# A change to a kernel

A Trainium2 kernel in raw Bass. Each change is traced through the code before it is run; then its result is given, and at the end why.

## The inputs

From the reference program:

~~~python
D_MODEL = 1024
BATCH = 1
SEQ = 256
DEPTH = 2
GRID_W = 64
CTX_LEN = 256
EPS = 1e-6
CONV_DIM = 512
CONV_WIDTH = 31
MLSTM_HEADS = 4
MLSTM_QK = 64
MLSTM_V = 128
MLSTM_CHUNK = 64
AB_SIZES = (CONV_DIM, CONV_DIM, MLSTM_HEADS * MLSTM_QK, MLSTM_HEADS * MLSTM_QK,
            MLSTM_HEADS * MLSTM_V, MLSTM_HEADS * MLSTM_V, 4 * MLSTM_HEADS)
AB_IN = sum(AB_SIZES)
AB_OUT = CONV_DIM + MLSTM_HEADS * MLSTM_V
MLA_HEADS = 16
MLA_Q_LORA = 512
MLA_KV_LORA = 256
MLA_NOPE = 64
MLA_ROPE = 32
MLA_V = 64
MLA_QK = MLA_NOPE + MLA_ROPE
MLA_IN = MLA_Q_LORA + MLA_KV_LORA + MLA_ROPE
ROPE_BASE = 10000.0
ATTN_BLOCK = 128
FFN_DIM = 2816
FFN_CONV_WIDTH = 3
HEAD_DIM = 64
ROPE_THETA = 10000.0
SWA_HEADS = 16
SWA_KV_HEADS = 4
SWA_WINDOW = 128
SWA_BLOCK = 128
SWA_Q = SWA_HEADS * HEAD_DIM
SWA_KV = SWA_KV_HEADS * HEAD_DIM
SWA_IN = SWA_Q + 2 * SWA_KV
NSA_HEADS = 16
NSA_KV_HEADS = 4
CMP_LEN = 32
CMP_STRIDE = 16
CMP_HIDDEN = 256
SEL_BLOCK = 64
SEL_TOPN = 16
NSA_WINDOW = 512
def setup_inputs(seed=0):
    out = dict(first_inputs(seed))
    for name, value in second_inputs(seed + 1).items():
        if name != "x":
            out[name + "_2"] = value
    return out
def setup_inputs(seed=0):
    import zlib
    import numpy as np
    out = dict(_drawn_inputs(seed))
    spreads = {}
    factors = {'ab_conv_b': 6.993,
     'ab_ln_b': 8.0,
     'ab_head_gain': 3.324,
     'mla_q_norm': 7.595,
     'mla_kv_norm': 4.507,
     'mla_q_gain': 8.0,
     'mla_k_gain': 8.0,
     'ffn_conv_b': 6.928,
     'a_sinks_2': 22.32,
     'b_cmp_pos_k_2': 8.0,
     'b_cmp_pos_v_2': 3.825,
     'b_cmp_k_w1_2': 4.328,
     'b_cmp_k_w2_2': 3.83}
    for name, (base, spread) in spreads.items():
        noise = np.random.default_rng([zlib.crc32(name.encode()), seed]).standard_normal(out[name].shape)
        drawn = base * np.exp(spread * noise) if base else spread * noise
        out[name] = jnp.asarray(drawn.astype(out[name].dtype))
    for name, factor in factors.items():
        out[name] = (out[name] * factor).astype(out[name].dtype)
    return out
~~~

## The kernel

This version passes the check below. Parts that the changes do not touch are left out, as marked.

~~~python
import math
import numpy as np
import concourse.bass as bass
# ... lines 4 to 9 stand in the diff
AX = mybir.AxisListType
P = 128
D = 1024
KD = D // P
T = 256
TT = T // P
NTOK = 2 * T
CONV, TAPS = 512, 31
PAD = (TAPS - 1) // 2
HEADS_M, QK_M, V_M = 4, 64, 128
H_MLA, NOPE, ROPE, V_MLA = 16, 64, 32, 64
QK_MLA = NOPE + ROPE
QL, KVL = 512, 256
FFN = 2816
FC = FFN // P
H2, HD, KV2 = 16, 64, 4
G2 = H2 // KV2
FF2 = 3584
F2 = FF2 // P
NEXP = 8
ADA_CHUNKS = 6 * D // 512
EXTRA = (2 * T - 1) // (P + 1)
CMP_LEN, CMP_STRIDE, CMP_HID = 32, 16, 256
NCMP = (T - CMP_LEN) // CMP_STRIDE + 1
# ... lines 34 to 40 stand in the diff
UPS = SLOT // UNIT
DPS = SLOT // DUNIT
DQ = D // DUNIT
PLAN = [
    ("ada0", 24), ("ab", 11), ("ada1", 24), ("ab_out", 4),
    ("ffn0_up", FC), ("ffn0_down", FC * DQ // DPS),
    ("mla_in", 3), ("mla_uq", 3), ("mla_ukv", 2), ("mla_out", 4),
    ("ffn1_up", FC), ("ffn1_down", FC * DQ // DPS),
    ("swa_in", 6), ("swa_out", 4),
    ("swiglu_up", F2), ("swiglu_down", F2 * DQ // DPS),
    ("nsa_in", 10), ("nsa_cmp", 4), ("nsa_out", 4),
    ("moe", NEXP * (F2 + F2 * DQ // DPS)),
]
BASE = {}
NSLOT = 0
for _name, _count in PLAN:
    BASE[_name] = NSLOT
    NSLOT += _count
TABLE = [
    ("c", 16), ("ada_b", 96), ("conv_w", 4 * TAPS), ("conv_b", 4), ("ln_g", 4), ("ln_b", 4),
    ("head_gain", 4), ("gate_b", 1), ("q_norm", 4), ("kv_norm", 2), ("q_gain", QK_MLA),
    ("k_gain", QK_MLA), ("ffn_cw", 2 * FC * 3), ("ffn_cb", 2 * FC), ("kr_w", KD * ROPE),
    ("ng_w", KD * 48), ("w2k", 2 * P), ("w2v", 2 * HD), ("router", KD * NEXP), ("sinks", H2),
    ("pos_k", LP), ("pos_v", LP), ("ln2_g", 4 * KD), ("ln2_b", 4 * KD),
# ... lines 65 to 79 stand in the diff
        if name not in ctx_sems:
            ctx_sems[name] = nc.alloc_semaphore(name)
        return ctx_sems[name]
# ... lines 83 to 91 stand in the diff
    band_b = nc.alloc_sbuf_tensor("band_b", [P, P], BF16)
    cmpm_b = nc.alloc_sbuf_tensor("cmpm_b", [P, TT * 16], BF16)
    arena = nc.alloc_sbuf_tensor("arena", [P, ARENA], F32)
# ... lines 95 to 100 stand in the diff
        for n in sizes:
            found.append(arena[:, at:at + n])
            at += n
        assert at <= ARENA, at
        return found
    ident = col("ident")
    table_ready, x_ready = sem("table_ready"), sem("x_ready")
    masks_ready, slot_read, out_stored = sem("masks_ready"), sem("slot_read"), sem("out_stored")
    weights_ready = [sem(f"weights_ready_{s}") for s in range(NS)]
    class Steps:
        def __init__(self, eng, name):
            self.eng, self.sem, self.n = eng, sem(name), 0
        def add(self, ins):
            ins.then_inc(self.sem, 1)
            self.n += 1
            return self.n
        def settle(self, n=None):
            self.eng.wait_ge(self.sem, self.n if n is None else n)
    class Slots:
        def __init__(self, pe):
            self.pe, self.n = pe, 0
        def take(self):
            s = self.n % NS
            self.pe.wait_ge(weights_ready[s], 16 * (self.n // NS + 1))
            self.n += 1
            return ring[:, s, :]
    taken = {}
    signals = {}
    class Signals:
        def __init__(self, kind, name, **adds):
            self.kind = kind
            self.base = {k: taken.get((kind, k), 0) for k in adds}
            for k, n in adds.items():
                taken[kind, k] = self.base[k] + n
            signals[name] = self
        def __getitem__(self, key):
            return sem(f"{self.kind}_{key}")
        def wait(self, eng, key, n):
            eng.wait_ge(self[key], self.base[key] + n)
    def slots_read(eng, stage, n):
# ... lines 141 to 146 stand in the diff
            act.eng.wait_ge(table_ready, 16)
            nc.scalar.activation(silu_c[:, :, :], col("c").rearrange("p (k s) -> p k s", k=KD),
# ... lines 149 to 154 stand in the diff
            nc.vector.tensor_copy(cmpm_b[:, :], col("cmp_mask")).then_inc(masks_ready, 1)
        def tensor(pe):
            pe.eng.wait_ge(table_ready, 16)
        return dict(name="start", scalar=scalar, vector=vector, tensor=tensor)
    def ada_row_bank(layer, chunk):
        return chunk % 2 if layer == 0 else 7
    def ada_columns(layer):
        return ps[:, 7, 0:96] if layer == 0 else ps[:, 5, 400:496]
    def ada_products(pe, layer, first, count):
        if first == 0:
            pe.eng.wait_ge(sem("silu_c_ready"), 1)
            if layer == 1:
                pe.eng.wait_ge(sem("mods0_ready"), 1)
        for s in range(first, first + count):
            chunk, half = s // 2, s % 2
            free = chunk - 1 if layer == 0 else chunk
            if half == 0 and free > 0:
                pe.eng.wait_ge(sem(f"ada{layer}_row"), free)
            w = pe.slots.take().rearrange("p (k c) -> p k c", k=4)
            for k in range(4):
                mm = nc.tensor.matmul(ps[0:2, ada_row_bank(layer, chunk), :], silu_c[:, 4 * half + k, :], w[:, k, :],
                                      start=(half == 0 and k == 0), stop=(half == 1 and k == 3))
            mm.then_inc(slot_read, 1)
# ... lines 178 to 194 stand in the diff
        dve.add(nc.vector.tensor_tensor(mods[:, layer, :, :], ada_columns(layer).rearrange("p (j s) -> p j s", s=2),
                                        b.to_broadcast([P, 48, 2]), ALU.add))
        dve.settle()
        v = mods[:, layer, :, :].rearrange("p (a b) s -> p a b s", a=2)[:, :, 8:16, :]
        nc.vector.tensor_scalar(v, v, 1.0, None, ALU.add).then_inc(sem(f"mods{layer}_ready"), 1)
    def ada0():
        def tensor(pe):
            for chunk in range(ADA_CHUNKS):
                ada_products(pe, 0, 2 * chunk, 2)
                if chunk:
                    ada_turns(pe, 0, chunk - 1, 1)
# ... lines 206 to 210 left out
    def modulate(name, layer, c0, shift, after):
        W = NTOK - c0
        G = Signals("norm", name, square=KD, meansq=1, std=1, scaled=KD, h=KD * (2 if c0 == 0 else 1))
        segs = [(0, 0), (T, 1)] if c0 == 0 else [(T, 1)]
        sq, std, rstd, tmp = carve(KD * W, W, W, KD * W)
        sq = sq.rearrange("p (k t) -> p k t", k=KD)
        tmp = tmp.rearrange("p (k t) -> p k t", k=KD)
        def scalar(act):
# ... lines 219 to 222 left out
            G.wait(act.eng, "meansq", 1)
            nc.scalar.activation(std, ps[:, 6, 0:W], ACT.Sqrt, bias=col("eps6")).then_inc(G["std"], 1)
            act.eng.wait_ge(sem(f"mods{layer}_ready"), 1)
            for k in range(KD):
                G.wait(act.eng, "scaled", k + 1)
# ... lines 228 to 232 left out
        def tensor(pe):
            for k in range(KD):
                G.wait(pe.eng, "square", k + 1)
# ... lines 236 to 238 left out
        def vector(dve):
            after(dve.eng)
            G.wait(dve.eng, "std", 1)
# ... lines 242 to 247 left out
    def h_block_ready(pe, name, c0, k):
        signals[name].wait(pe.eng, "h", (k + 1) * (2 if c0 == 0 else 1))
    def mixer0():
# ... lines 251 to 275 left out
        def tensor(pe):
            eng = pe.eng
            for b in range(4):
# ... lines 279 to 287 left out
                mm.then_inc(slot_read, 1)
# ... lines 289 to 291 left out
            mm.then_inc(slot_read, 1)
            for s, banks in enumerate([(5, 6), (0, 1)]):
# ... lines 294 to 300 left out
                mm.then_inc(slot_read, 1)
            eng.wait_ge(sem("conv_in_ready"), 4)
            eng.wait_ge(sem("m_qk_ready"), 2)
            for s in range(2):
# ... lines 305 to 309 left out
                mm.then_inc(slot_read, 1)
# ... lines 311 to 313 left out
            for s, banks in enumerate([(0, 1), (4, 2)]):
# ... lines 315 to 319 left out
                mm.then_inc(slot_read, 1)
# ... lines 321 to 325 left out
            for i in range(2 * HEADS_M):
# ... lines 327 to 332 left out
                if d == 0:
                    if i:
                        eng.wait_ge(sem("m_weights_ready"), i)
                    for j in range(4):
                        t0 = 0 if j < 2 else T
# ... lines 338 to 349 left out
                for t in range(4):
                    src = sources[d][t]
# ... lines 352 to 370 left out
        def scalar(act):
# ... lines 372 to 389 left out
            for t, bank in enumerate((2, 3, 5, 6)):
                nc.scalar.activation(v1[:, t, :, 0:V_M], ps[:, bank, :].rearrange("p (h v) -> p h v", h=HEADS_M),
                                     ACT.Copy).then_inc(sem("m_v_ready"), 1)
# ... lines 393 to 422 left out
            nc.scalar.activation(gi, ps[:, 4, :], ACT.Sqrt, bias=col("eps6")).then_inc(sem("conv_std_ready"), 1)
# ... lines 424 to 430 left out
        def gpsimd(pool):
            signals["mix0_mod"].wait(pool.eng, "h", 2 * KD)
# ... lines 433 to 436 left out
        def vector(dve):
# ... lines 438 to 492 left out
            for i in range(2 * HEADS_M):
# ... lines 494 to 522 left out
                dst = hs if d == 0 else tmp4
# ... lines 524 to 558 left out
    def out_proj(name, plan, c0, ready, layer=None, gate=None, src=None):
        G = Signals("residual", name, x=KD)
        W = NTOK - c0
        src = h if src is None else src
        def tensor(pe):
            ready(pe.eng)
            for s in range(KD // UPS):
                w = units(pe.slots.take())
                for u in range(UPS):
                    for k in range(KD):
                        mm = nc.tensor.matmul(ps[:, s * UPS + u, 0:W], w[:, u, k, :], src[:, k, c0:NTOK],
                                              start=(k == 0), stop=(k == KD - 1))
                mm.then_inc(slot_read, 1)
        def vector(dve):
            for m in range(KD):
                slots_read(dve.eng, plan, m // UPS + 1)
                residual(m, ps[:, m, 0:W], c0, layer, gate, G["x"])
        return dict(name=name, tensor=tensor, vector=vector)
    def residual(m, y, c0, layer, gate, signal):
        if gate is None:
            nc.vector.scalar_tensor_tensor(x[:, m, c0:NTOK], x[:, m, c0:NTOK], ALPHA, y, ALU.mult, ALU.add)\
              .then_inc(signal, 1)
            return
        segs = [(0, 0), (T, 1)] if c0 == 0 else [(T, 1)]
        for t0, s in segs:
            ins = nc.vector.scalar_tensor_tensor(x[:, m, t0:t0 + T], y[:, t0 - c0:t0 - c0 + T],
# ... lines 585 to 595 stand in the diff
        t2 = t2.rearrange("p (b t) -> p b t", b=2)
        cw = col("ffn_cw").rearrange("p (l f w) -> p l f w", l=2, w=3)
# ... lines 598 to 613 stand in the diff
                if q >= 2:
                    R.wait(pe.eng, "x", 2 * (q - 1))
                for f in range(nblk):
                    n = q * nblk + f
                    if n % DPS == 0:
                        w = pe.slots.take().rearrange("p (n m c) -> p n m c", n=DPS, m=2)
                    for m in range(2):
                        mm = nc.tensor.matmul(ps[:, 4 + 2 * (q % 2) + m, 0:W], w[:, n % DPS, m, :], hid[:, f, :],
                                              start=(f == 0), stop=(f == nblk - 1))
# ... lines 623 to 642 stand in the diff
                    dve.add(nc.vector.tensor_scalar(t, g, cw[:, layer, f, 1:2], cb[:, layer, f:f + 1],
                                                    ALU.mult, ALU.add))
                    dve.settle()
                    dve.add(nc.vector.scalar_tensor_tensor(t[:, :, 1:T], g[:, :, 0:T - 1], cw[:, layer, f, 0:1],
                                                           t[:, :, 1:T], ALU.mult, ALU.add))
                    dve.settle()
                    nc.vector.scalar_tensor_tensor(t[:, :, 0:T - 1], g[:, :, 1:T], cw[:, layer, f, 2:3],
                                                   t[:, :, 0:T - 1], ALU.mult, ALU.add)\
                      .then_inc(G["conv"], 1)
                G.wait(dve.eng, "act", f + 1)
                nc.vector.tensor_tensor(hid[:, f, :], t2[:, f % 2, :], ps[:, 2 * (f % 2) + 1, 0:W], ALU.mult)\
                  .then_inc(G["hidden"], 1)
            for q in range(DQ):
                slots_read(dve.eng, f"{name}_down", -(-(q + 1) * nblk // DPS))
                for m in range(2):
                    residual(2 * q + m, ps[:, 4 + 2 * (q % 2) + m, 0:W], c0, layer, gate, R["x"])
        return dict(name=name, tensor=tensor, scalar=scalar, vector=vector)
    def attention(name, n_it, scores, segments, factors, values, exp_scale, before):
        nseg = max(len(segments(i)) for i in range(n_it))
        G = Signals("attention", name, scores=n_it, max=n_it, exp=n_it, probs=n_it, turn=n_it, turned=n_it,
# ... lines 663 to 665 left out
        p = arena[:, base:base + 2 * PW].rearrange("p (b c) -> p b c", b=2)
        pt = arena[:, base + 2 * PW:base + 2 * PW + 2 * 640].rearrange("p (b j t) -> p b j t", b=2, j=5)
        st = arena[:, base + 2 * PW + 1280:base + 2 * PW + 1280 + 64].rearrange("p (b c) -> p b c", b=2)
        def tensor(pe):
            before(pe.eng)
            for step in range(n_it + 2):
                if step < n_it:
                    if step >= 2:
                        G.wait(pe.eng, "exp", step - 1)
                        G.wait(pe.eng, "turned", step - 1)
                    scores(step).then_inc(G["scores"], 1)
                if 1 <= step <= n_it:
                    it = step - 1
                    G.wait(pe.eng, "probs", it + 1)
                    if it >= 2:
                        G.wait(pe.eng, "turned", it - 1)
                    for j, (c, n, _) in enumerate(values(it)):
                        dst = ps[0:n, 4 + it % 2, j * P:(j + 1) * P] if j < 4 else ps[0:n, 2 + it % 2, P:2 * P]
                        mm = nc.tensor.transpose(dst, p[:, it % 2, c:c + n], ident)
                    mm.then_inc(G["turn"], 1)
                if step >= 2:
# ... lines 687 to 689 left out
                    G.wait(pe.eng, "turned", it + 1)
                    if pair >= 2 and head % 2 == 0 and i == 0:
                        G.wait(pe.eng, "pair", pair - 1)
# ... lines 693 to 697 left out
        def scalar(act):
            for step in range(n_it + 2):
                if step < n_it:
                    it = step
                    G.wait(act.eng, "max", it + 1)
                    if it >= 2:
                        G.wait(act.eng, "turn", it - 1)
# ... lines 705 to 715 left out
                if step >= 2:
                    it = step - 2
                    head, i = it // TT, it % TT
                    if head % 2 == 1 and i == TT - 1:
                        G.wait(act.eng, "out", it + 1)
                        nc.scalar.activation(h[:, head // 2, T:NTOK], ps[:, 6 + (head // 2) % 2, 0:T], ACT.Copy)\
                          .then_inc(G["pair"], 1)
        def vector(dve):
            for step in range(n_it + 2):
                if step >= 2:
                    it = step - 2
                    b = it % 2
                    G.wait(dve.eng, "turn", it + 1)
                    if it >= 2:
                        G.wait(dve.eng, "out", it - 1)
# ... lines 731 to 739 left out
                if 1 <= step <= n_it:
                    it = step - 1
                    b = it % 2
                    G.wait(dve.eng, "exp", it + 1)
# ... lines 744 to 754 left out
                if step < n_it:
                    it = step
                    b = it % 2
                    G.wait(dve.eng, "scores", it + 1)
                    segs = segments(it)
                    n = 0
                    while n < len(segs):
                        bank, c0, w, _ = segs[n]
# ... lines 763 to 778 left out
    KT0, QT0, V0 = 0, H_MLA * NTOK, H_MLA * NTOK + H_MLA * T
    ATT_BASE = V0 + 4 * H_MLA * V_MLA
    def mla_proj():
        name = "mla"
        kT = arena[0:QK_MLA, KT0:QT0].rearrange("p (h t) -> p h t", h=H_MLA)
        qT = arena[0:QK_MLA, QT0:V0].rearrange("p (h t) -> p h t", h=H_MLA)
        v = arena[:, V0:ATT_BASE].rearrange("p (t h c) -> p t h c", t=4, h=H_MLA)
        at = ATT_BASE
        w96 = H_MLA * QK_MLA
        tile = arena[:, at:at + w96].rearrange("p (h c) -> p h c", h=H_MLA)
        sq = arena[:, at + w96:at + 2 * w96].rearrange("p (h c) -> p h c", h=H_MLA)
        at += 2 * w96
# ... lines 791 to 804 stand in the diff
            eng = pe.eng
            for s in range(2):
                w = units(pe.slots.take())
                for u in range(UPS):
                    for k in range(KD):
                        if s == 0 and u == 0:
                            h_block_ready(pe, "mla_mod", 0, k)
                        mm = nc.tensor.matmul(ps[:, 2 * s + u, 0:T], w[:, u, k, :], h[:, k, T:NTOK],
                                              start=(k == 0), stop=(k == KD - 1))
                mm.then_inc(slot_read, 1)
            w = units(pe.slots.take())
            for u in range(UPS):
# ... lines 817 to 819 left out
            mm.then_inc(slot_read, 1)
# ... lines 821 to 837 left out
            for n in range(3):
# ... lines 839 to 843 left out
                mm.then_inc(slot_read, 1)
            w0 = pe.slots.take().rearrange("p (n k c) -> p n k c", n=2, k=2)
            w1 = pe.slots.take().rearrange("p (n k c) -> p n k c", n=2, k=2)
            for n, (kind, t) in enumerate(tiles):
                if kind == "k":
                    eng.wait_ge(S("q_raw"), 6)
# ... lines 850 to 852 left out
                    for c in range(4):
# ... lines 854 to 859 left out
                        else:
                            mm.then_inc(slot_read, 1)
# ... lines 862 to 869 left out
        def scalar(act):
# ... lines 871 to 880 left out
            nc.scalar.activation(stk, ps[:, 7, :], ACT.Sqrt, bias=col("eps6")).then_inc(S("stk"), 1)
            eng.wait_ge(S("msq"), 1)
            nc.scalar.activation(stq, ps[:, 6, 0:T], ACT.Sqrt, bias=col("eps6")).then_inc(S("stq"), 1)
            for n in range(3):
                slots_read(eng, "mla_uq", n + 1)
                for t in range(2):
                    nc.scalar.activation(q_raw[:, t, n * 512:(n + 1) * 512], ps[:, 2 * n + t, :], ACT.Copy)\
                      .then_inc(S("q_raw"), 1)
            for n, (kind, t) in enumerate(tiles):
                if n:
                    eng.wait_ge(S("turn"), 4 * n)
                if kind == "q":
                    eng.wait_ge(S("q_raw"), 6)
                    nc.scalar.activation(tile.rearrange("p h c -> p (h c)"), q_raw[:, t, :], ACT.Copy)\
                      .then_inc(S("tile"), 1)
                else:
# ... lines 897 to 901 left out
                    nc.scalar.activation(tile[:, :, NOPE:QK_MLA], kr[:, t:t + 1, :].to_broadcast([P, H_MLA, ROPE]),
                                         ACT.Copy).then_inc(S("tile"), 1)
# ... lines 904 to 917 left out
        def turned_out(eng, unit, n, c):
            kind, t = tiles[n]
            dst = (qT if kind == "q" else kT)[:, 4 * c:4 * c + 4, t * P:(t + 1) * P]
            src = ps[0:QK_MLA, 4 + c, :].rearrange("p (h t) -> p h t", h=4)
            eng.wait_ge(S("turn"), 4 * n + c + 1)
            if unit is nc.scalar:
                if 4 * n + c:
                    eng.wait_ge(S("turned"), 4 * n + c)
                nc.scalar.activation(dst, src, ACT.Copy).then_inc(S("turned"), 1)
            else:
                eng.wait_ge(S("turned"), 4 * n + c)
                nc.vector.tensor_copy(dst, src).then_inc(S("turned"), 1)
# ... lines 930 to 997 left out
    def layer_norm(name, after, which):
        G = Signals("ln", name, mean=1, square=KD, var=1, centred=KD, std=1, scaled=KD, x=KD)
# ... lines 1000 to 1002 left out
        def tensor(pe):
# ... lines 1004 to 1007 left out
            for k in range(KD):
                G.wait(pe.eng, "square", k + 1)
                mm = nc.tensor.matmul(ps[:, 1, 0:T], col("over1024"), sq[:, k, :], start=(k == 0), stop=(k == KD - 1))
            mm.then_inc(G["var"], 1)
        def vector(dve):
            after(dve.eng, KD)
            G.wait(dve.eng, "mean", 1)
# ... lines 1015 to 1017 left out
            G.wait(dve.eng, "std", 1)
            dve.add(nc.vector.reciprocal(rstd, std))
            dve.settle()
            G.wait(dve.eng, "square", KD)
            for k in range(KD):
                nc.vector.tensor_tensor(cen[:, k, :], cen[:, k, :], rstd, ALU.mult).then_inc(G["scaled"], 1)
        def scalar(act):
            for k in range(KD):
                G.wait(act.eng, "centred", k + 1)
                nc.scalar.activation(sq[:, k, :], cen[:, k, :], ACT.Square).then_inc(G["square"], 1)
            G.wait(act.eng, "var", 1)
            nc.scalar.activation(std, ps[:, 1, 0:T], ACT.Sqrt, bias=col("eps5")).then_inc(G["std"], 1)
            g = col("ln2_g").rearrange("p (n k) -> p n k", n=4)
            b = col("ln2_b").rearrange("p (n k) -> p n k", n=4)
            for k in range(KD):
                G.wait(act.eng, "scaled", k + 1)
# ... lines 1034 to 1036 left out
    def swa():
# ... lines 1038 to 1045 left out
        S = lambda s: sem(f"swa_{s}")
# ... lines 1047 to 1049 left out
        def tensor(pe):
            for s in range(5):
# ... lines 1052 to 1054 left out
                for u in range(UPS):
                    for kk in range(KD):
                        if s == 0 and u == 0:
                            signals["ffn1"].wait(pe.eng, "x", kk + 1)
                        mm = nc.tensor.matmul(ps[:, (2 * s + u) % 8, 0:T], w[:, u, kk, :], x[:, kk, T:NTOK],
                                              start=(kk == 0), stop=(kk == KD - 1))
                mm.then_inc(slot_read, 1)
# ... lines 1062 to 1067 left out
            mm.then_inc(slot_read, 1)
            rotate_tensor(pe, name, jobs, lambda n: pe.eng.wait_ge(S("copied"), 10), (4, 5, 6, 7))
        def scalar(act):
            for b in range(10):
                slots_read(act.eng, "swa_in", b // 2 + 1)
                dst = q[:, b, :] if b < 8 else k[:, b - 8, :]
                nc.scalar.activation(dst, ps[:, b % 8, 0:T], ACT.Copy).then_inc(S("copied"), 1)
            slots_read(act.eng, "swa_in", 6)
            for t in range(TT):
                nc.scalar.activation(v[:, t, :], ps[:, 2 + t, 0:T], ACT.Copy).then_inc(S("v"), 1)
        def vector(dve):
            rotate_vector(dve, name, jobs, t1, (4, 5, 6, 7))
        def scores(it):
            head, i = it // TT, it % TT
            half = slice(64 * (head % 2), 64 * (head % 2) + 64)
            W = (i + 1) * P
# ... lines 1084 to 1088 left out
        def before(eng):
# ... lines 1090 to 1099 left out
        for n, (src, plain, rot, dst) in enumerate(jobs):
# ... lines 1101 to 1111 left out
        for n, (src, plain, rot, dst) in enumerate(jobs):
# ... lines 1113 to 1129 left out
    def nsa():
# ... lines 1131 to 1147 left out
        S = lambda s: sem(f"nsa_{s}")
# ... lines 1149 to 1161 left out
        def tensor(pe):
            eng = pe.eng
            for s in range(8):
# ... lines 1165 to 1167 left out
                for u in range(UPS):
                    for k in range(KD):
                        if s == 0 and u == 0:
                            signals["ln2"].wait(eng, "x", k + 1)
                        mm = nc.tensor.matmul(ps[:, (2 * s + u) % 8, 0:T], w[:, u, k, :], x[:, k, T:NTOK],
                                              start=(k == 0), stop=(k == KD - 1))
                mm.then_inc(slot_read, 1)
            eng.wait_ge(S("copied"), 10)
            for s in range(2):
# ... lines 1177 to 1181 left out
                mm.then_inc(slot_read, 1)
# ... lines 1183 to 1190 left out
            for n in range(2):
# ... lines 1192 to 1194 left out
                for m in range(2):
# ... lines 1196 to 1199 left out
                    mm.then_inc(slot_read, 1)
# ... lines 1201 to 1214 left out
        def scalar(act):
            eng = act.eng
            for b in range(16):
                slots_read(eng, "nsa_in", b // 2 + 1)
                dst = q[:, b, :] if b < 8 else kvs[:, (b - 8) // 2, b % 2, :]
                nc.scalar.activation(dst, ps[:, b % 8, 0:T], ACT.Copy).then_inc(S("copied"), 1)
# ... lines 1221 to 1232 left out
            nc.scalar.activation(kcc, ps[:, 3, 0:NB], ACT.Copy).then_inc(S("kcc"), 1)
            eng.wait_ge(S("vcc_done"), 1)
            nc.scalar.activation(vcc[0:NCMP, :, :], ps[0:NCMP, 2, 0:KV2 * HD].rearrange("p (g c) -> p g c", g=KV2),
                                 ACT.Copy).then_inc(S("vcc"), 1)
# ... lines 1237 to 1241 left out
                dve.add(nc.vector.tensor_scalar(gc, gc, col("cmp_valid")[:, t:t + 1], None, ALU.mult))
# ... lines 1243 to 1251 left out
        def scores(it):
# ... lines 1253 to 1255 left out
            W = (i + 1) * P
# ... lines 1257 to 1264 left out
        def segments(it):
            W = (it % TT + 1) * P
# ... lines 1267 to 1272 left out
        def values(it):
            head, i = it // TT, it % TT
            g = head // G2
            W = (i + 1) * P
            vals = [(n * W + j * P, P, v[:, j, n, g * HD:(g + 1) * HD]) for n in range(2) for j in range(i + 1)]
            return vals + [(2 * W, NCMP, vcc[0:NCMP, g, :])]
        def before(eng):
# ... lines 1280 to 1285 left out
    def moe():
# ... lines 1287 to 1292 left out
        x_tok, xc, hid, t1, S_, Sg, GT, y, lg, mx8, ix8, pick, gate, RK, GV, sel, part, sm = carve(
# ... lines 1294 to 1299 left out
        S_ = S_.rearrange("p (t s) -> p t s", t=TT)
# ... lines 1301 to 1305 left out
        gate = gate.rearrange("p (t e) -> p t e", t=TT)
        RK = RK.rearrange("p (t r) -> p t r", t=TT)
        GV = GV.rearrange("p (t r) -> p t r", t=TT)
# ... lines 1309 to 1312 left out
        S = lambda s: sem(f"moe_{s}")
# ... lines 1314 to 1317 left out
        def extra_slots(sync):
            sp = sync.eng
            n = round_count(sp)
            with sp.If(n > NEXP):
                with sp.Fori(NEXP, n) as r:
                    e = sp.value_load(rounds_u[0:1, bass.ds(r - (NEXP - 1), 1)], min_val=0, max_val=NEXP - 1)
                    for i in range(NSL):
                        s = (first + i) % NS
                        sp.wait_ge(slot_read, r * NSL + (first + i + 1 - NS))
                        sp.dma_start(ring[:, s, :],
                                     stream[bass.ds(e * NSL + (first + i), 1), :, :].rearrange("o p c -> (o p) c"))\
                          .then_inc(weights_ready[s], 16)
# ... lines 1330 to 1335 left out
        def tensor(pe):
            eng = pe.eng
            rw = col("router").rearrange("p (k e) -> p k e", k=KD)
            for k in range(KD):
                signals["ln3"].wait(eng, "x", k + 1)
# ... lines 1341 to 1362 left out
            with eng.Fori(0, n) as r:
                def slot(i):
                    eng.wait_ge(weights_ready[(first + i) % NS], r * (16 * NSL // NS) + 16 * ((first + i) // NS + 1))
# ... lines 1366 to 1368 left out
                for g in range(NG):
                    if g >= 2:
                        eng.wait_ge(S("hidden"), r * NG + (g - 1))
                    for j in range(GRP):
# ... lines 1373 to 1377 left out
                        mm.then_inc(slot_read, 1)
# ... lines 1379 to 1384 left out
                for f in range(F2):
# ... lines 1386 to 1392 left out
                    if f % 2 == 1:
                        mm.then_inc(slot_read, 1)
# ... lines 1395 to 1405 left out
        def scalar(act):
# ... lines 1407 to 1410 left out
            for t in range(TT):
                eng.wait_ge(S("x_turn"), t + 1)
                nc.scalar.activation(x_tok[:, t, :, :], ps[:, 2 + 2 * t:4 + 2 * t, :].rearrange("p a (k c) -> p (a k) c", c=P),
                                     ACT.Copy).then_inc(S("x_tok"), 1)
# ... lines 1415 to 1420 left out
            with eng.Fori(0, n) as r:
                for g in range(NG):
                    eng.wait_ge(slot_read, r * NSL + (first + GRP * (g + 1)))
# ... lines 1424 to 1426 left out
                    if g == 3:
                        eng.wait_ge(S("sg_turn"), r + 1)
                        nc.scalar.activation(GT[:, :], ps[:, 6, 0:T], ACT.Copy).then_inc(S("GT"), 1)
                eng.wait_ge(slot_read, r * NSL + (first + NSL))
                nc.scalar.activation(y[:, 0:512], ps[:, 4, :], ACT.Copy).then_inc(S("y_act"), 1)
# ... lines 1432 to 1436 left out
                ins = nc.vector.tensor_scalar(S_[:, t, :], col("iota"), RK[:, t, r], None, ALU.is_equal)
            ins.then_inc(signal, 1)
        def vector(dve):
# ... lines 1440 to 1447 left out
            nc.vector.tensor_tensor(sm[:, 0:2], mx8[:, :, 1], mx8[:, :, 0], ALU.subtract).then_inc(S("diff"), 1)
# ... lines 1449 to 1503 left out
            signals["ln3"].wait(eng, "x", KD)
# ... lines 1505 to 1510 left out
            with eng.Fori(0, n) as r:
                for t in range(TT):
                    ins = nc.vector.tensor_scalar(Sg[:, t, :], col("iota"), RK[:, t, bass.ds(r, 1)],
                                                  GV[:, t, bass.ds(r, 1)], ALU.is_equal, ALU.mult)
# ... lines 1515 to 1522 left out
                eng.wait_ge(slot_read, r * NSL + (first + NSL))
# ... lines 1524 to 1535 left out
            for k in range(KD):
                nc.vector.tensor_copy(x[:, k, T:NTOK], x[:, k, 0:T]).then_inc(S("x"), 1)
        return dict(name="moe", tensor=tensor, scalar=scalar, vector=vector, sync=extra_slots)
    def add(*items):
        for s in items:
            stages.append(s)
    def done(name, key):
        return lambda eng, n=None: signals[name].wait(eng, key, KD if n is None else n)
    def mixer0_ready(eng):
        eng.wait_ge(sem("mix0_cat"), 4)
        eng.wait_ge(sem("mix0_cat_h"), 4)
    def moe_ready(eng, n):
        eng.wait_ge(sem("moe_x"), n)
    add(start(), ada0())
# ... lines 1550 to 1564 stand in the diff
    add(layer_norm("ln3", done("nsa_out", "x"), 2))
    add(moe())
    add(layer_norm("ln4", moe_ready, 3))
    final = "ln4"
    used = NSLOT
    if upto is not None:
        n = [s["name"] for s in stages].index(upto[0])
        stages = stages[:n + 1]
        final, used = upto[1], upto[2]
    class Engine:
        def __init__(self, eng, steps):
            self.eng = eng
            own = Steps(eng, steps)
            self.add, self.settle = own.add, own.settle
            self.slots = Slots(eng)
    def run(engine, part):
        for s in stages:
            if part in s:
                s[part](engine)
# ... lines 1584 to 1590 stand in the diff
                sp.dma_start(ring[:, s, :], stream[s]).then_inc(weights_ready[s], 16)
            with sp.Fori(1, used // NS) as r:
                for s in range(NS):
                    sp.wait_ge(slot_read, r * NS + (s + 1 - NS))
                    sp.dma_start(ring[:, s, :], stream[bass.ds(r * NS + s, 1), :, :].rearrange("o p c -> (o p) c"))\
                      .then_inc(weights_ready[s], 16)
            for n in range(used // NS * NS, used):
                sp.wait_ge(slot_read, n + 1 - NS)
                sp.dma_start(ring[:, n % NS, :], stream[n]).then_inc(weights_ready[n % NS], 16)
            run(Engine(sp, "sync_steps"), "sync")
            signals[final].wait(sp, "x", KD)
            sp.dma_start(out, x[:, :, T:NTOK] if upto is None else x[:, :, :]).then_inc(out_stored, 16)
            sp.wait_ge(out_stored, 16)
# ... lines 1604 to 1619 left out
    per = SLOT // u.shape[2]
# ... lines 1621 to 1632 left out
def weight_stream(i):
# ... lines 1634 to 1645 left out
    parts = {
# ... lines 1647 to 1671 left out
    for name, count in PLAN:
        at = BASE[name]
# ... lines 1674 to 1736 left out
    row = np.repeat(np.arange(T // grid, dtype=f32), grid)
# ... lines 1738 to 1773 left out
~~~

## The check

Each version is built for the chip and then run in the instruction-level simulator with its race detector on. The run must end, and the outputs must be finite and agree with the reference within bounds. A version can fail by a data race, a semaphore race, a deadlock, NaN or inf, wrong values, a read of memory that it has not written, or a refusal by the build. The simulator fills memory that was never written with NaN and refuses most reads of bytes that still belong to an earlier tile. The race detector takes semaphore waits and drains, with what follows from them, as order. Queue order serves between TensorE's matmuls and transposes, except in the row-tile case below; on another engine it does not order a compute instruction's write after an earlier compute instruction's read, whatever the distance. It also counts as data races, when nothing orders them, two engines on one PSUM bank and 32-partition quadrant, reads included; two matmuls from different row tiles of one tiling mode into one bank and quadrant; and two Pool instructions in which different Q7 cores both read or both write the same 16 partitions, the cores being counted from each operand's start partition. A wait on an engine's compute instruction covers its earlier compute instructions. Most reads of SBUF or PSUM bytes last written under another tensor's name are refused, padding included.

## Change 1, to the kernel above

~~~diff
--- before.py
+++ after.py
@@ -4,6 +4,7 @@
 from concourse import mybir
 from concourse.alu_op_type import AluOpType as ALU
 F32 = mybir.dt.float32
+F32R = mybir.dt.float32r
 BF16 = mybir.dt.bfloat16
 U32 = mybir.dt.uint32
 ACT = mybir.ActivationFunctionType
@@ -34,7 +35,7 @@
 LP = CMP_LEN * HD // P
 ALPHA = (2 * 2) ** 0.25
 NEG = -1e30
-NS = 7
+NS = 3
 SLOT = 2048
 UNIT = KD * P
 DUNIT = 256
@@ -65,15 +66,16 @@
     ("ident", P), ("over1024", P), ("over512", P), ("over256", P),
     ("rot", P), ("dup0", P), ("dup1", P), ("rdup0", P), ("rdup1", P),
     ("cos2", T), ("sin2", T), ("cos1", TT * 16), ("sin1", TT * 16),
-    ("causal", P), ("band", P), ("m_mask", 2 * P), ("cmp_mask", TT * 16), ("cmp_valid", TT),
-    ("iota", P), ("before", P), ("eps6", 1), ("eps5", 1),
+    ("m_mask", 2 * P), ("cmp_valid", TT), ("iota", P), ("before", P), ("eps6", 1), ("eps5", 1),
+    ("causal", P), ("band", P), ("cmp_mask", TT * 16),
 ]
 COL = {}
 NTAB = 0
 for _name, _count in TABLE:
     COL[_name] = (NTAB, _count)
     NTAB += _count
-ARENA = 24600
+NRES = COL["causal"][0]
+ARENA = 21280
 def program(nc, stream, table, x_in, out, upto=None):
     ctx_sems = {}
     def sem(name):
@@ -83,9 +85,9 @@
     ring = nc.alloc_sbuf_tensor("ring", [P, NS, SLOT], F32)
     x = nc.alloc_sbuf_tensor("x", [P, KD, NTOK], F32)
     h = nc.alloc_sbuf_tensor("h", [P, KD, NTOK], F32)
-    tab = nc.alloc_sbuf_tensor("tab", [P, NTAB], F32)
+    tab = nc.alloc_sbuf_tensor("tab", [P, NRES], F32)
     mods = nc.alloc_sbuf_tensor("mods", [P, 2, 48, 2], F32)
-    ada_rows = nc.alloc_sbuf_tensor("ada_rows", [2, 2, 512], F32)
+    ada_rows = nc.alloc_sbuf_tensor("ada_rows", [34, 512], F32)
     silu_c = nc.alloc_sbuf_tensor("silu_c", [P, KD, 2], F32)
     ident_b = nc.alloc_sbuf_tensor("ident_b", [P, P], BF16)
     causal_b = nc.alloc_sbuf_tensor("causal_b", [P, P], BF16)
@@ -95,6 +97,8 @@
     ps = nc.alloc_psum_tensor("ps", [P, 8, 512], F32)
     def col(name):
         a, n = COL[name]
+        if a >= NRES:
+            return arena[:, ARENA - NTAB + a:ARENA - NTAB + a + n]
         return tab[:, a:a + n]
     def carve(*sizes):
         at, found = 0, []
@@ -141,6 +145,59 @@
         eng.wait_ge(slot_read, BASE[stage] + n)
     def units(slot):
         return slot.rearrange("p (u k c) -> p u k c", u=UPS, k=KD)
+    PARTS = 12 * UNIT
+    parts = nc.alloc_sbuf_tensor("parts", [P, PARTS], F32R)
+    class Cut:
+        def __init__(self, name, stage, W, nu):
+            self.stage, self.nu = stage, nu
+            self.buffers = nb = (PARTS - 2 * KD * W) // (2 * UNIT)
+            at = KD * W
+            self.x_lead = parts[:, 0:at].rearrange("p (k t) -> p k t", k=KD)
+            self.x_rest = parts[:, at:2 * at].rearrange("p (k t) -> p k t", k=KD)
+            w = parts[:, 2 * at:2 * at + 2 * nb * UNIT].rearrange("p (a b k c) -> p a b k c", a=2, b=nb, k=KD)
+            self.w_lead, self.w_rest = w[:, 0], w[:, 1]
+            self.G = Signals("cut", name + "_cut", x_lead=KD, x_rest=KD, lead=nu, rest=nu // 2, product=nu)
+        def lead(self, act, g):
+            if g >= self.nu:
+                return
+            n = BASE[self.stage] + g // UPS
+            act.eng.wait_ge(weights_ready[n % NS], 16 * (n // NS + 1))
+            if g >= self.buffers:
+                self.G.wait(act.eng, "product", g - self.buffers + 1)
+            nc.scalar.activation(self.w_lead[:, g % self.buffers], units(ring[:, n % NS, :])[:, g % UPS], ACT.Copy)\
+              .then_inc(self.G["lead"], 1)
+        def rest(self, dve, g):
+            if g >= self.nu:
+                return
+            n = BASE[self.stage] + g // UPS
+            self.G.wait(dve.eng, "lead", g + 1)
+            nc.vector.tensor_tensor(self.w_rest[:, g % self.buffers], units(ring[:, n % NS, :])[:, g % UPS],
+                                    self.w_lead[:, g % self.buffers].bitcast(F32), ALU.subtract)\
+              .then_inc(slot_read if g % UPS == UPS - 1 else self.G["rest"], 1)
+        def input_lead(self, act, k, src):
+            nc.scalar.activation(self.x_lead[:, k, :], src, ACT.Copy).then_inc(self.G["x_lead"], 1)
+        def input_rest(self, dve, k, src):
+            self.G.wait(dve.eng, "x_lead", k + 1)
+            nc.vector.tensor_tensor(self.x_rest[:, k, :], src, self.x_lead[:, k, :].bitcast(F32), ALU.subtract)\
+              .then_inc(self.G["x_rest"], 1)
+        def unit(self, pe, g, dst, t0=0):
+            if g % UPS == UPS - 1:
+                slots_read(pe.eng, self.stage, g // UPS + 1)
+            else:
+                assert pe.slots.n == BASE[self.stage] + g // UPS
+                pe.slots.n += 1
+                self.G.wait(pe.eng, "rest", g // UPS + 1)
+            wl, wr = self.w_lead[:, g % self.buffers], self.w_rest[:, g % self.buffers]
+            for k in range(KD):
+                if g == 0:
+                    self.G.wait(pe.eng, "x_rest", k + 1)
+                xl, xr = self.x_lead[:, k, t0:], self.x_rest[:, k, t0:]
+                nc.tensor.matmul(dst, wl[:, k, :], xl, start=(k == 0), stop=False)
+                nc.tensor.matmul(dst, wl[:, k, :], xr, start=False, stop=False)
+                mm = nc.tensor.matmul(dst, wr[:, k, :], xl, start=False, stop=(k == KD - 1))
+            mm.then_inc(self.G["product"], 1)
+        def done(self, eng, g):
+            self.G.wait(eng, "product", g)
     stages = []
     def start():
         def scalar(act):
@@ -149,6 +206,7 @@
                                  ACT.Silu).then_inc(sem("silu_c_ready"), 1)
         def vector(dve):
             dve.eng.wait_ge(table_ready, 16)
+            dve.eng.wait_ge(sem("start_masks_in"), 16)
             nc.vector.tensor_copy(ident_b[:, :], ident)
             nc.vector.tensor_copy(causal_b[:, :], col("causal"))
             nc.vector.tensor_copy(band_b[:, :], col("band"))
@@ -178,17 +236,21 @@
     def ada_turns(pe, layer, first, count):
         for chunk in range(first, first + count):
             pe.eng.wait_ge(sem(f"ada{layer}_row"), chunk + 1)
+            if chunk:
+                pe.eng.wait_ge(sem(f"ada{layer}_turned"), chunk)
+            g = 32 * (chunk % 2)
             for j in range(4):
                 blk = 4 * chunk + j
                 mm = nc.tensor.transpose(ada_columns(layer)[:, 2 * blk:2 * blk + 2],
-                                         ada_rows[:, chunk % 2, j * P:(j + 1) * P], ident[0:2, 0:2])
+                                         ada_rows[g:g + 2, j * P:(j + 1) * P], ident[g:g + 2, g:g + 2])
             mm.then_inc(sem(f"ada{layer}_turned"), 1)
     def ada_rows_out(eng, copy, layer, first, count):
         for chunk in range(first, first + count):
             slots_read(eng, f"ada{layer}", 2 * (chunk + 1))
             if chunk >= 2:
                 eng.wait_ge(sem(f"ada{layer}_turned"), chunk - 1)
-            copy(ada_rows[:, chunk % 2, :], ps[0:2, ada_row_bank(layer, chunk), :]).then_inc(sem(f"ada{layer}_row"), 1)
+            g = 32 * (chunk % 2)
+            copy(ada_rows[g:g + 2, :], ps[0:2, ada_row_bank(layer, chunk), :]).then_inc(sem(f"ada{layer}_row"), 1)
     def ada_vectors(dve, layer):
         dve.eng.wait_ge(sem(f"ada{layer}_turned"), ADA_CHUNKS)
         b = col("ada_b").rearrange("p (l j o) -> p l j o", l=2, o=1)[:, layer]
@@ -585,11 +647,12 @@
                                                  mods[:, layer, gate * 8 + m, s:s + 1], x[:, m, t0:t0 + T],
                                                  ALU.mult, ALU.add)
         ins.then_inc(signal, 1)
-    def ffn(name, nblk, c0, conv, layer, gate, h_ready, src):
+    def ffn(name, nblk, c0, conv, layer, gate, src_ready, src):
         W = NTOK - c0
         nseg = W // T
         G = Signals("ffn", name, hidden=nblk, conv=nblk if conv else 0, act=nblk)
         R = Signals("residual", name, x=KD)
+        C = Cut(name, f"{name}_up", W, 2 * nblk)
         hid, t1, t2 = carve(nblk * W, 2 * W, 2 * W)
         hid = hid.rearrange("p (f t) -> p f t", f=nblk)
         t1 = t1.rearrange("p (b t) -> p b t", b=2)
@@ -598,16 +661,10 @@
         cb = col("ffn_cb").rearrange("p (l f) -> p l f", l=2)
         def tensor(pe):
             for f in range(nblk):
-                w = units(pe.slots.take())
                 if f >= 2:
                     G.wait(pe.eng, "hidden", f - 1)
                 for c in range(2):
-                    for k in range(KD):
-                        if f == 0 and c == 0:
-                            h_ready(pe, k)
-                        mm = nc.tensor.matmul(ps[:, 2 * (f % 2) + c, 0:W], w[:, c, k, :], src[:, k, c0:NTOK],
-                                              start=(k == 0), stop=(k == KD - 1))
-                mm.then_inc(slot_read, 1)
+                    C.unit(pe, 2 * f + c, ps[:, 2 * (f % 2) + c, 0:W])
             G.wait(pe.eng, "hidden", nblk)
             w = None
             for q in range(DQ):
@@ -623,20 +680,35 @@
                     if n % DPS == DPS - 1:
                         mm.then_inc(slot_read, 1)
         def scalar(act):
+            C.lead(act, 0)
+            for k in range(KD):
+                src_ready(act, k)
+                C.input_lead(act, k, src[:, k, c0:NTOK])
+            for g in range(1, C.buffers):
+                C.lead(act, g)
             for f in range(nblk):
+                for c in range(2):
+                    C.lead(act, 2 * f + C.buffers + c)
                 if conv:
                     G.wait(act.eng, "conv", f + 1)
                     nc.scalar.activation(t2[:, f % 2, :], t1[:, f % 2, :], ACT.Gelu_apprx_tanh)\
                       .then_inc(G["act"], 1)
                 else:
-                    slots_read(act.eng, f"{name}_up", f + 1)
+                    C.done(act.eng, 2 * f + 2)
                     if f >= 2:
                         G.wait(act.eng, "hidden", f - 1)
                     nc.scalar.activation(t2[:, f % 2, :], ps[:, 2 * (f % 2), 0:W], ACT.Silu)\
                       .then_inc(G["act"], 1)
         def vector(dve):
+            C.rest(dve, 0)
+            for k in range(KD):
+                C.input_rest(dve, k, src[:, k, c0:NTOK])
+            for g in range(1, C.buffers):
+                C.rest(dve, g)
             for f in range(nblk):
-                slots_read(dve.eng, f"{name}_up", f + 1)
+                for c in range(2):
+                    C.rest(dve, 2 * f + C.buffers + c)
+                C.done(dve.eng, 2 * f + 2)
                 if conv:
                     g = ps[:, 2 * (f % 2), 0:W].rearrange("p (s t) -> p s t", s=nseg)
                     t = t1[:, f % 2, :].rearrange("p (s t) -> p s t", s=nseg)
@@ -791,14 +863,14 @@
         kr = arena[:, at:at + 4 * ROPE].rearrange("p (t c) -> p t c", t=4)
         st = arena[:, at + 128:at + 128 + 64]
         at += 192
-        q_raw = arena[:, at:at + 2 * w96].rearrange("p (t c) -> p t c", t=2)
-        assert at + 2 * w96 <= ARENA, at + 2 * w96
+        assert at <= ARENA
         cqn = arena[:, KT0:KT0 + 4 * T].rearrange("p (b t) -> p b t", b=4)
         sqq = arena[:, KT0 + 1024:KT0 + 2048].rearrange("p (b t) -> p b t", b=4)
         sqk = arena[:, KT0 + 2048:KT0 + 3072].rearrange("p (b t) -> p b t", b=2)
         stq, rq = arena[:, KT0 + 3072:KT0 + 3328], arena[:, KT0 + 3328:KT0 + 3584]
         stk, rk = arena[:, KT0 + 3584:KT0 + 4096], arena[:, KT0 + 4096:KT0 + 4608]
         ckn = h
+        q_raw = h.rearrange("p k t -> p (k t)")[:, 2 * NTOK:2 * NTOK + 2 * w96].rearrange("p (t c) -> p t c", t=2)
         tiles = [("q", 0), ("q", 1)] + [("k", t) for t in range(4)]
         S = lambda s: sem(f"mla_{s}")
         def tensor(pe):
@@ -1550,15 +1622,15 @@
     add(modulate("mix0_mod", 0, 0, 0, lambda eng: eng.wait_ge(x_ready, 16)), mixer0())
     add(out_proj("mix0_out", "ab_out", 0, mixer0_ready, 0, 2))
     add(modulate("ffn0_mod", 0, 0, 3, done("mix0_out", "x")))
-    add(ffn("ffn0", FC, 0, True, 0, 5, lambda pe, k: h_block_ready(pe, "ffn0_mod", 0, k), h))
+    add(ffn("ffn0", FC, 0, True, 0, 5, lambda act, k: h_block_ready(act, "ffn0_mod", 0, k), h))
     add(modulate("mla_mod", 1, 0, 0, done("ffn0", "x")), mla_proj(), mla_attention())
     add(out_proj("mla_out", "mla_out", T, done("mla_att", "pair"), 1, 2))
     add(modulate("ffn1_mod", 1, T, 3, done("mla_out", "x")))
-    add(ffn("ffn1", FC, T, True, 1, 5, lambda pe, k: h_block_ready(pe, "ffn1_mod", T, k), h))
+    add(ffn("ffn1", FC, T, True, 1, 5, lambda act, k: h_block_ready(act, "ffn1_mod", T, k), h))
     add(*swa())
     add(out_proj("swa_out", "swa_out", T, done("swa", "pair")))
     add(layer_norm("ln1", done("swa_out", "x"), 0))
-    add(ffn("swiglu", F2, T, False, None, None, lambda pe, k: signals["ln1"].wait(pe.eng, "x", k + 1), x))
+    add(ffn("swiglu", F2, T, False, None, None, lambda act, k: signals["ln1"].wait(act.eng, "x", k + 1), x))
     add(layer_norm("ln2", done("swiglu", "x"), 1))
     add(*nsa())
     add(out_proj("nsa_out", "nsa_out", T, done("nsa", "pair")))
@@ -1584,7 +1656,8 @@
     with nc.Block() as block:
         @block.sync
         def _(sp):
-            sp.dma_start(tab[:, :], table).then_inc(table_ready, 16)
+            sp.dma_start(tab[:, :], table[:, 0:NRES]).then_inc(table_ready, 16)
+            sp.dma_start(arena[:, ARENA - NTAB + NRES:ARENA], table[:, NRES:NTAB]).then_inc(sem("start_masks_in"), 16)
             sp.dma_start(ring[:, 0, :], stream[0]).then_inc(weights_ready[0], 16)
             sp.dma_start(x[:, :, :], x_in).then_inc(x_ready, 16)
             for s in range(1, NS):
~~~

### Trace

1. Hunks in order.
- F32R is named; `NS` goes 7 to 3.
- `causal`, `band`, `cmp_mask` move to the end of TABLE and into the top of `arena`; `NRES` splits the table; ARENA drops to 21280.
- `tab` shrinks; `ada_rows` becomes [34, 512]; `col` branches.
- `parts` and class `Cut` arrive, with semaphores `cut_x_lead`, `cut_x_rest`, `cut_lead`, `cut_rest`, `cut_product`. `slot_read` is now also incremented by Vector.
- `start` waits on `start_masks_in`.
- ada rows go to partitions 0-1 or 32-33, with a new PE wait.
- `ffn` up products go through Cut (banks 0-3).
- `q_raw` moves into `h`.
- `src_ready` is called with the ACT engine.
- The table is loaded by two DMAs.

2. Space. NRES sums to 4071 and the moved masks to 288, so NTAB is 4359. Before, in words: ring 14336, x and h 8192, tab 4359, mods 192, ada_rows 1024, silu 16, arena 24600, in all 52719, or 210876 bytes. After: 6144 + 8192 + 4071 + 192 + 512 + 16 + 21280 + 12288 = 52695, or 210780 bytes. The bf16 masks add 832 to both. The new total of 211612 bytes for these tensors is 96 below the old one and under about 208 KiB.

3. Does a three-slot ring still count correctly? PLAN sums to 547 slots. `sp.Fori(1, 547 // 3)` covers slots 3 to 545 after the prefill of 0, 1, 2; the tail loads 546. In moe, NSL is 28 + 14 = 42, and `16*NSL // NS` = 224 is exact since 3 divides 42. The most slots seen held together are `w0` and `w1` of mla_ukv: two, so slot three can still arrive. Some take lines are left out. No starvation appears in the printed ones.

4. `slot_read` now has two incrementers. Can a Vector increment overtake a PE one? The first is at g = 1, after `C.rest(dve, 0)` and all eight `input_rest`. Those wait on `x_lead`, which follows `src_ready`. For ffn0 that is `h` of ffn0_mod, whose Vector part waits for `mix0_out` x, whose residuals wait `slots_read(dve.eng, plan, m // UPS + 1)` up to ab_out's fourth slot. All 63 earlier increments are therefore in. ffn1 follows mla_out and swiglu follows swa_out through ln1 in the same way. At the far end PE's first down increment follows `G.wait(pe.eng, "hidden", nblk)`, after every Vector increment. The count at each wait has one meaning.

5. Ring reuse: the sync engine refills once `slot_read` passes. Vector's odd-unit subtract covers its even one, and each waited on `lead`, so the ACT reads are covered too. PE no longer reads the ring here, and `pe.slots.n += 1` on the even unit keeps its count: 22 even units, 22 slots.

6. Cut with W = 512: buffers = (12288 - 8192) / 2048 = 2. First trip: ACT does lead 0, eight inputs, lead 1; at f=0 lead 2 waits product 1 and lead 3 waits product 2. PE's unit 0 needs rest 1 (the first even increment) and x_rest; unit 1 needs `slot_read` BASE+1. Vector gives both before its loop. Vector f=0 does rest 2 and 3, `done(2)`, then conv, act and hidden. Middle trip f=10: leads 22 and 23 wait products 21 and 22, which are units 20 and 21; PE is past `hidden` 9, given at f=9, and their rests came at f=9. Last trip f=21: leads 44 and 45 return at `g >= self.nu`. No cycle. With W = 256 there are 4 buffers; ACT at f=0 waits products 1 and 2, whose rests were issued before the loop, and slots 0 and 1 suffice for them.

7. Are buffers overwritten while read? ACT rewrites `w_lead[g % b]` after product g-b+1, so PE is done, and PE had waited on the rest of that unit, so Vector's read is over. `w_rest` is written after `lead` g, which carries the same wait.

Between FFNs, lead 0 of ffn1 has no product wait. Its slot 108 is refilled after `slot_read` 106, reached by PE well after ffn0's products, and ACT waits on `weights_ready`. Swiglu's slot 151 follows 149 alike. Both are ordered.

8. PSUM banks 0-3 at f=0: the old direct `h_ready` on PE is gone. PE now waits `x_rest`, a Vector instruction behind all residual reads and behind ACT's `src_ready`. For swiglu that also covers ln1's reads of banks 0 and 1. Later, f ≥ 2 still waits hidden f-1. In swiglu, residual writes `x` after reading it as `src`; the chain x_rest, PE, down slot orders that write after the reads of ACT and Vector.

9. Operands: both matmul sides are F32R from `parts`, written as F32R by ACT and Vector, with at most 512 columns, one bank. Subtracting reads `bitcast(F32)` of the same tensor. Products lead·lead, lead·rest and rest·lead leave only rest·rest out, a small loss. `start` is true only on k=0's first and `stop` on the last, one group per bank. The Trainium skill's page on PSUM warns that a second opening in the same bank and quadrant would clear the bits; none is open.

10. ada rows: chunk 1 transposes `ada_rows[32:34]` with `ident[32:34, 32:34]`, matching start partitions and a true 2×2 identity. Chunks alternate row tiles 0 and 32 into one bank. The Trainium skill's PSUM page states that row tiles writing one bank must be synchronised. `if chunk: pe.eng.wait_ge(sem(f"ada{layer}_turned"), chunk)` waits for the previous chunk's last transpose, so they never overlap. The copy back into a row group waits turned chunk-1, which is the chunk two earlier. Output at partition 32 is a legal quadrant start.

11. Masks at arena columns 20992 to 21279: the DMA signals `start_masks_in`, and Vector waits before converting. Printed later readers use none of these as fp32 columns. Modulate carves only 9216 words, and its later writers of `arena` follow Vector's `scaled`. How high mixer0 or nsa reach is in left-out lines; `carve` asserts its own bound.

12. `q_raw` occupies h words 1024 to 4095, exactly its end, while `ckn` holds two blocks, 0 to 1023. ACT writes it after `slots_read(eng, "mla_uq", n + 1)`, behind PE's mla_in reads of `h`; the kr product's lines are left out, but kr must precede the `ckn` overwrite of the same `h`. Only ACT reads `q_raw`, and attention's writes of `h` come after the tile, turn and scores chain. The mla scratch now ends at 16384 + 3072 + 192 = 19648.

13. Weighing: no printed line yields a fault. The riskiest new access is Vector's `slot_read` increment standing in for PE's, closed by `input_rest` preceding unit 1 and by `G.wait(pe.eng, "hidden", nblk)`. Remaining doubt lies in left-out arena extents and F32R operand rules. The forecast is a pass.

Verdict before the run: it passes the check (chance of passing: 82 in 100).

### Result

The version passed the check.

## Why change 1 passed

A near version failed with a data race:

~~~text
PsumBankConflict: PSUM bank conflict (core 0): PE WRITE(ps) and the earlier PE WRITE(ps) both use PSUM bank 7, partitions 0-31, and nothing orders them: the earlier instruction is PE instruction #20 and engine PE is only synchronized with PE instructions through #16. PSUM collision: two Tensor Engine matmuls from different row tiles (stationary operands at SBUF partitions 0 and 32, tiling mode 32x128) write the same PSUM bank quadrant (partitions 0-127 and 0-127) without ordering. The PE array runs different row tiles of one tiling mode concurrently; on trn2 this is NRT error 1004 (PSUM_COLLISION) at 4 or more fp32 columns per matmul and silently wrong sums at 1-2 columns.
[cut]
~~~

From that version to this one:

~~~diff
--- before.py
+++ after.py
@@ -237,4 +237,6 @@
         for chunk in range(first, first + count):
             pe.eng.wait_ge(sem(f"ada{layer}_row"), chunk + 1)
+            if chunk:
+                pe.eng.wait_ge(sem(f"ada{layer}_turned"), chunk)
             g = 32 * (chunk % 2)
             for j in range(4):
~~~

The easiest break is the move of odd chunks to `ada_rows[32:34]`. With `g = 32 * (chunk % 2)`, even chunks are transposed from row tile 0 and odd ones from row tile 32, and for layer 0 all of them write bank 7 (`ps[:, 7, 0:96]`). The PSUM page says row tiles may not write one bank at the same time and that software must order them, and the message repeats it. TensorE queue order does not serve there, as the check's own statement says.

The near version lacks only `if chunk: pe.eng.wait_ge(sem(f"ada{layer}_turned"), chunk)`. Its message names bank 7, SBUF partitions 0 and 32, an earlier PE #20, and order only through #16. Likely #20 is chunk 0's last transpose: 8 + 8 products of chunks 0 and 1 come first, then four transposes. The remaining wait, `ada{layer}_row` at chunk + 1, traces back to `slots_read` of chunk 1, whose last product would be #16.

The added wait needs the increment on the previous chunk's last transpose, and so covers #20. The message states that such a conflict at one or two columns gives silently wrong sums on trn2; each transpose here writes two columns.

The trace in hindsight. The forecast was right. Step 10 decided it: it quoted the wait and the row-tile rule that the near version breaks, though step 13 called Vector's `slot_read` increment the riskiest access. One false step: step 6 says "`hidden` 9, given at f=9". The ninth increment comes at f=8; only the rests of units 20 and 21 come at f=9, so the finding of no cycle stands. The space sums over the printed tensors, the 547 slots and the 9216 and 19648 words recount correctly. Steps 3, 11 and 12 rested partly on left-out lines (slot takes, mixer0 and nsa extents, readers of `q_raw`). The pass settles for the checker the doubts about arena extents and F32R operands; the chip is not run.

To carry over. When a change moves matmul or transpose operands to another start partition, check whether instructions from different row tiles of one tiling mode now write one PSUM bank and quadrant, and whether a completion wait or an explicit drain stands between them, since TensorE queue order does not serve there.
